# A change to a kernel

A Trainium2 kernel in raw Bass for eight cores. Each change is traced through the code before it is run; then its result is given, and at the end why.

## The inputs

From the reference program:

~~~python
D_MODEL = 2048
BATCH = 1
SEQ = 2048
DEPTH = 1
CHUNK = 64
N_META = 16
D_MIX = D_MODEL
HEAD_DIM = 64
D_ATTN = D_MIX // 2
N_HEADS = D_ATTN // HEAD_DIM
N_KV_HEADS = max(1, N_HEADS // 8)
Q_PER_KV = N_HEADS // N_KV_HEADS
D_KV = N_KV_HEADS * HEAD_DIM
WINDOW = 128
WINDOW_CHUNKS = WINDOW // CHUNK
D_POOL = D_MIX - D_ATTN
POOL_SIZES = (2, 4, 8, 16)
N_POOL_GROUPS = len(POOL_SIZES)
POOL_GROUP = D_POOL // N_POOL_GROUPS
D_IN = D_ATTN + 2 * D_KV + D_ATTN + 2 * D_POOL
ROPE_THETA = 10000.0
EPS = 1e-5
NEG = -1e30
kernel_name = "hybrid_swa_sink_pool_meta_block"
_drawn_inputs = setup_inputs
def setup_inputs(seed: int = 0) -> dict:
    key = jax.random.key(seed)
    ks = jax.random.split(key, 10)
    f32 = jnp.float32
    x = jax.random.normal(ks[0], (BATCH, SEQ, D_MODEL), f32)
    meta_tokens = jax.random.normal(ks[1], (N_META, D_MODEL), f32)
    norm_gain = 1.0 + 0.02 * jax.random.normal(ks[2], (DEPTH, D_MODEL), f32)
    w_in = jax.random.normal(ks[3], (DEPTH, D_MODEL, D_IN), f32) * D_MODEL ** -0.5
    attn_sinks = 0.5 * jax.random.normal(ks[4], (DEPTH, N_HEADS), f32)
    pool_w = jax.random.normal(ks[5], (DEPTH, N_POOL_GROUPS, POOL_GROUP, POOL_GROUP), f32) * POOL_GROUP ** -0.5
    pool_scale = 1.0 + 0.1 * jax.random.normal(ks[6], (DEPTH, D_POOL), f32)
    w_out = jax.random.normal(ks[7], (DEPTH, D_MIX, D_MODEL), f32) * D_MIX ** -0.5
    final_norm_gain = 1.0 + 0.02 * jax.random.normal(ks[8], (D_MODEL,), f32)
    return {"x": x, "meta_tokens": meta_tokens, "norm_gain": norm_gain, "w_in": w_in,
            "attn_sinks": attn_sinks, "pool_w": pool_w, "pool_scale": pool_scale,
            "w_out": w_out, "final_norm_gain": final_norm_gain}
def setup_inputs(seed=0):
    import zlib
    import numpy as np
    out = dict(_drawn_inputs(seed))
    spreads = {}
    factors = {'meta_tokens': 2.91, 'norm_gain': 5.422, 'attn_sinks': 8.0, 'final_norm_gain': 2.86}
    for name, (base, spread) in spreads.items():
        noise = np.random.default_rng([zlib.crc32(name.encode()), seed]).standard_normal(out[name].shape)
        drawn = base * np.exp(spread * noise) if base else spread * noise
        out[name] = __import__('jax').numpy.asarray(drawn.astype(out[name].dtype))
    for name, factor in factors.items():
        out[name] = (out[name] * factor).astype(out[name].dtype)
    return out
~~~

## The kernel

This version passes the check below. Parts that the changes do not touch are left out, as marked.

~~~python
from contextlib import ExitStack
import concourse.bass as bass
import numpy as np
from concourse import mybir
F32 = mybir.dt.float32
F32R = mybir.dt.float32r
ALU = mybir.AluOpType
ACT = mybir.ActivationFunctionType
AX_X = mybir.AxisListType.X
ts = bass.ts
CORES = 8
P = 128
D = 2048
KT = D // P
SEQ = 2048
TOK = SEQ // CORES
TILES = TOK // P
META = 16
CHUNK = 64
DH = 64
HALF = DH // 2
HEADS = 16
KVH = 2
PAIRS = HEADS // 2
PPK = PAIRS // KVH
BAND = 2 * CHUNK
KEYS = BAND + META
WINDOWS = TOK // CHUNK
D_ATTN = HEADS * DH
D_POOL = D - D_ATTN
GROUPS = 4
GROUP = D_POOL // GROUPS
HIST = 16
HALO = P
COLS = HALO + TOK
U0 = HALO - HIST
UCOLS = HIST + TOK
EPS = 1e-5
NEG = -1e30
BANK = 512
COL_Q, COL_K = 0, D_ATTN
COL_GA = D_ATTN + 2 * KVH * DH
COL_U = COL_GA + D_ATTN
COL_GP = COL_U + D_POOL
D_IN = COL_GP + D_POOL
UNIT = 1024
Q_UNITS = KT * BANK // UNIT
KV_COLS = 2 * KVH * DH
KV_UNITS = KT * KV_COLS // UNIT
U_TILES = D_POOL // P
U_UNITS = KT * P // UNIT
A_TILES = D_ATTN // P
GATES = D // P
OUTS = D // BANK
PAIRED = 2
FIRST = 2 * PAIRED
# ... lines 57 to 69 left out
SEQUENCE = _sequence()
UNITS = len(SEQUENCE)
AT = {u: n for n, u in enumerate(SEQUENCE)}
AT_Q1, AT_OUT = AT["q", 1, PAIRED], AT["out", 0, 0]
Q_BANKS = ((0, 1), (5, 7))
PW_AT = [AT["pw", w, 0] for w in range(2)]
U_END = [AT["u", j, U_UNITS - 1] for j in range(U_TILES)]
GATE_END = [AT["gate", j, U_UNITS - 1] for j in range(GATES)]
FEATURES = [(kind, j) for kind, j, i in SEQUENCE if kind in ("u", "gate") and i == 0]
FEATURE_NO = {f: m for m, f in enumerate(FEATURES)}
OUT_END = [AT["out", c, Q_UNITS - 1] for c in range(OUTS)]
HALO_STEP = 4
HALO_STEPS = KT // HALO_STEP
RAW_RING, W_RING = 3, 4
EARLY_RING = 7
EARLY = 6 * EARLY_RING
EXTRA = 4
LAST_SLOTS = W_RING + EXTRA
def slot_of(n):
    if n < AT_OUT:
        return n % W_RING
    i = (n - AT_OUT) % LAST_SLOTS
    return (AT_OUT + i) % W_RING if i < W_RING else i
def freed_by(n):
    if n < AT_OUT + W_RING:
        return n - W_RING + 1
    if n < AT_OUT + LAST_SLOTS:
        return AT_OUT
    return n - LAST_SLOTS + 1
def raw_slot(n):
    return n % EARLY_RING if n < EARLY else n % RAW_RING
def raw_use(n):
    if n < EARLY:
        return n // EARLY_RING
    return EARLY // EARLY_RING + n // RAW_RING - EARLY // RAW_RING
def raw_freed_by(n):
    if n < EARLY:
        return n - EARLY_RING + 1
    if n < EARLY + RAW_RING:
        return EARLY - EARLY_RING + raw_slot(n) + 1
    return n - RAW_RING + 1
def _split_times():
    times, done = [], FIRST
    for n in range(UNITS):
        ahead = W_RING - 1
        if n >= AT_OUT:
            ahead = min(LAST_SLOTS - 1, W_RING - 1 + (n - AT_OUT) // 2)
        end = min(UNITS, n + ahead + 1)
        times.append(range(done, end))
        done = max(done, end)
    return times
SPLITS_AT = _split_times()
HALO_SQUARES_AT = [AT["kv", 0, g] + 1 for g in range(HALO_STEPS)]
SQUARES_AT = [6 + i for i in range(KT // 2)]
ROTATE_AT = (AT["q", 0, Q_UNITS - 1] + 2, AT["q", 1, Q_UNITS - 1] + 1)
KV_END = AT["kv", 0, KV_UNITS - 1]
RSTD_AT = AT_Q1 + 2
RSTD_ROW_AT = AT_Q1 + 4
K_AT = AT_Q1 + 9
Q_AT = (AT_Q1 + 8, AT_Q1 + 13)
SCORES_AT = (30, 36, 44, 53)
HIGH_FIRST = 10
PROBS_AT = {(c, v): SCORES_AT[c] + 5 + 3 * v for c in range(WINDOWS) for v in range(KVH)}
ATTEND_AT = {(c, v): SCORES_AT[c] + 8 + 3 * v for c in range(WINDOWS) for v in range(KVH)}
PV_AT = [max(ATTEND_AT[c, KVH - 1], GATE_END[A_TILES - 1] + 2) + 1 for c in range(WINDOWS)]
MIX_AT = [max(PV_AT[2 * t + 1], SCORES_AT[-1] + 8) + 1 for t in range(TILES)]
POOLED_AT = [U_END[j] + 3 for j in range(U_TILES)]
POOLED_HIGH_AT = [POOLED_AT[j] if j < 4 else max(POOLED_AT[j], PW_AT[0] + 1) for j in range(U_TILES)]
X_SUMS = KT // 2 - 1 + HALO_STEPS - 1
SUM_ORDER = (("own", 1), ("halo", 1), ("own", 2), ("own", 3), ("halo", 2), ("own", 4), ("own", 5), ("own", 6),
             ("halo", 3), ("own", 7))
H_AT = [EARLY + 1 + 4 * i for i in range(2 * TILES)]
LAST_PIECES = [(0, slice(0, BANK)), (1, slice(0, BANK // 2)), (1, slice(BANK // 2, BANK))]
LAST_BANKS = (0, 1, 4)
LAST_PIECE = [max(i for i, (s, _) in enumerate(LAST_PIECES) if s == t) for t in range(TILES)]
PARTS = OUTS + 1
F_SUM, F_BASE, F_MS, F_RSTD = range(PARTS, PARTS + 4)
WARM_UP = 4
N_CONST = 6
def build(nc, x_t, x_halo_t, x_own, weights, gain, sinks, pool_scale, fgain, rope_c, ident_c, mask_c, out):
    ctx = ExitStack()
    with ctx:
        def sb(name, shape, dt=F32, where=ctx):
            return where.enter_context(nc.sbuf_tensor(name, shape, dt))
        def sem(name):
            return ctx.enter_context(nc.semaphore(name))
        raw = sb("raw", [P, RAW_RING, UNIT])
        w = sb("w", [P, W_RING, 2, UNIT], F32R)
        wh, wl = w[:, :, 0, :], w[:, :, 1, :]
        h = sb("h", [P, TILES, D])
        region = ExitStack()
        xw_h = sb("xw_h", [P, EXTRA, UNIT], F32R, region)
# ... lines 162 to 167 left out
        before = ExitStack()
# ... lines 169 to 189 left out
        h_squares = sb("h_squares", [P, TILES, 2, BANK])
# ... lines 191 to 207 left out
        VCOLS = (2 * KVH + 1) * DH
# ... lines 209 to 213 left out
        p_l = sb("p_l", [P, PPK * P], F32R)
        pm = sb("pm", [96, PPK * P], F32R)
        rstd_row = sb("rstd_row", [P, UCOLS])
        u_buf = sb("u_buf", [P, 2, UCOLS])
        s_a = sb("s_a", [P, UCOLS])
        s_b = sb("s_b", [P, UCOLS])
        dif = sb("dif", [P, 2, TOK])
        ident = sb("ident", [P, P])
        ident_r = sb("ident_r", [P, P], F32R)
        gain_c = sb("gain_c", [P, KT])
        pscale = sb("pscale", [P, U_TILES])
        sink_c = sb("sink_c", [P, PAIRS])
        mask = sb("mask", [P, 1])
        stat = sb("stat", [P, 2, 7, PAIRS])
        nrm = sb("nrm", [P, 2, 1 + TILES])
        fin = sb("fin", [P, TILES, PARTS + 4])
        half_c = sb("half_c", [P, 1 + TILES])
        ps = ctx.enter_context(nc.psum_tensor("ps", [P, 8, BANK], F32))
        gain_in, const_in, zeroed, ident_ready, h_in = (
            sem("gain_in"), sem("const_in"), sem("zeroed"), sem("ident_ready"), sem("h_in"))
        x_first = [sem(f"x_first{k}") for k in range(FIRST)]
        w_first = [sem(f"w_first{k}") for k in range(2 * FIRST)]
        x_in = [sem(f"x_in{i}") for i in range(KT // 2)]
        raw_in = [sem(f"raw_in{i}") for i in range(EARLY_RING)]
        w_high, w_low, unit_done, acc_done = sem("w_high"), sem("w_low"), sem("unit_done"), sem("acc_done")
        halo_in = [sem(f"halo_in{g}") for g in range(HALO_STEPS)]
        halo_hi, halo_lo, halo_sq = sem("halo_hi"), sem("halo_lo"), sem("halo_sq")
        half_high, half_low, x_hi, x_lo = sem("half_high"), sem("half_low"), sem("x_hi"), sem("x_lo")
        x_sums, x_ms, rstd_ready = sem("x_sums"), sem("x_ms"), sem("rstd_ready")
        x_sq_act, rstd_wide, rstd_tp, rstd_ev = sem("x_sq_act"), sem("rstd_wide"), sem("rstd_tp"), sem("rstd_ev")
        q_evac, q_chain, q_rot, q_hi, q_lo, q_tp, q_ev_a, q_ev_v = (
            sem("q_evac"), sem("q_chain"), sem("q_rot"), sem("q_hi"), sem("q_lo"), sem("q_tp"), sem("q_ev_a"),
            sem("q_ev_v"))
        kv_halves, kv_evac, k_chain, k_rot, k_tp, k_hi, k_lo = (
            sem("kv_halves"), sem("kv_evac"), sem("k_chain"), sem("k_rot"), sem("k_tp"), sem("k_hi"), sem("k_lo"))
        v_moved, v_hi, v_lo = sem("v_moved"), sem("v_hi"), sem("v_lo")
        f_evac, u_sum, dif_ready, dif_hi, dif_lo = (
            sem("f_evac"), sem("u_sum"), sem("dif_ready"), sem("dif_hi"), sem("dif_lo"))
        y_evac, g_halves = sem("y_evac"), sem("g_halves")
        s_done, s_chain, max_ready, exp_done, r_ready, p_norm = (
            sem("s_done"), sem("s_chain"), sem("max_ready"), sem("exp_done"), sem("r_ready"), sem("p_norm"))
        p_tp, pm_hi, pt_hi, pt_lo, pv_done, pv_evac = (
            sem("p_tp"), sem("pm_hi"), sem("pt_hi"), sem("pt_lo"), sem("pv_done"), sem("pv_evac"))
        g_tanh, g_silu, att_hi, att_lo, mix_f, mix_hi, mix_lo = (
            sem("g_tanh"), sem("g_silu"), sem("att_hi"), sem("att_lo"), sem("mix_f"), sem("mix_hi"), sem("mix_lo"))
        fg_in, h_sum, h_sq, h_gain = sem("fg_in"), sem("h_sum"), sem("h_sq"), sem("h_gain")
        f_sum, f_base, f_ms, f_r, out_a, out_v, stored = (
            sem("f_sum"), sem("f_base"), sem("f_ms"), sem("f_r"), sem("out_a"), sem("out_v"), sem("stored"))
        rstd_b = sq[:].rearrange("p s c -> p (s c)")[:, 0:COLS].rearrange("p (t c) -> p t c", c=P)
        def out_bank(c, t):
            return 2 * ((c + 1) % 2) + t
        def prob(c):
            return (prob_a, prob_b)[c % 2]
        def fin_at(t, i):
            return fin[:, t, i:i + 1]
        def heads(ap, n):
            return ap.rearrange("p (h d) -> p h d", h=n)
        early_raw = h[:].rearrange("p t (s c) -> p (t s) c", c=UNIT)
        def first_unit(k, g):
            return 2 * (k // 2) + g
        def raw_buf(n):
            i = raw_slot(n)
            return raw[:, i, :] if i < RAW_RING else early_raw[:, i - RAW_RING, :]
        def split_slot(n, base, extra):
            s = slot_of(n)
            return base[:, s, :] if s < W_RING else extra[:, s - W_RING, :]
        def history(j):
            return 2 << (j // 2)
        def pool_tile_sums(j):
            return sum(i // 2 + 1 for i in range(j + 1))
        def v_blocks(ap):
            return ap[..., DH:VCOLS].rearrange("p w (v d) -> p w v d", v=KVH)[..., 0:DH]
        def pad_v(v, first):
            return v[:].rearrange("p (t c) d -> p t c d", c=2)[:, :, first, :]
        def meta_v(v, row):
            return v[row:row + META, DH:VCOLS].rearrange("p (v d) -> p v d", v=KVH)[:, :, 0:DH]
        def key_parts(kwin):
            by_chunk = kwin[:].rearrange("p (t c) v k -> p c v t k", c=2)
            for v in range(KVH):
                for c in range(2):
                    lo = CHUNK * (c + 1)
                    yield (by_chunk[:, c, v, :, 0:BAND],
                           ps[:, 6 + v, lo:lo + TILES * P].rearrange("p (t k) -> p t k", t=TILES))
            for v in range(KVH):
                yield kwin[:, :, v, BAND:KEYS], ps[:, 6 + v, 0:META].unsqueeze(1).broadcast_to([P, WINDOWS, META])
        block = ctx.enter_context(nc.Block())
        @block.sync
        def _(sp):
            def load(n):
                if n >= EARLY_RING:
                    sp.wait_ge(w_low, raw_freed_by(n))
                sp.dma_start(raw_buf(n), weights[n]).then_inc(raw_in[raw_slot(n)], 16)
# ... lines 306 to 322 left out
            for n in range(AT_Q1, UNITS):
                load(n)
                if n in H_AT:
# ... lines 326 to 328 left out
                    cols = ts(half, D // 2)
                    sp.dma_start(h[:, t, cols], x_own[t, :, cols]).then_inc(h_in, 16)
                if n == AT_OUT:
                    sp.wait_ge(s_done, WINDOWS)
                    sp.dma_start(fg[:], fgain.broadcast_to([P, D])).then_inc(fg_in, 16)
            for t in range(TILES):
                for i, (scaled, c) in enumerate(((out_v, 2), (out_a, 0), (out_v, 3), (out_a, 1))):
                    sp.wait_ge(scaled, 2 * t + i // 2 + 1)
                    sp.dma_start(out[ts(t, P), ts(c, BANK)], h[:, t, ts(c, BANK)]).then_inc(stored, 16)
            sp.wait_ge(stored, 16 * OUTS * TILES)
        @block.gpsimd
        def _(pool):
# ... lines 341 to 343 left out
            for done, (rows, i) in enumerate(SUM_ORDER):
                if done:
                    pool.wait_ge(x_sums, done)
                if rows == "own":
                    pool.wait_ge(x_sq_act, i + 1)
                    first = xt[:, 0:2, :] if i == 1 else sq_sum[:]
                    nc.gpsimd.tensor_tensor(sq_sum[:], first, xt[:, 2 * i:2 * i + 2, :], ALU.add).then_inc(x_sums, 1)
                else:
                    pool.wait_ge(halo_sq, i + 1)
# ... lines 353 to 363 left out
            def window_sums(j):
# ... lines 365 to 368 left out
                for k in range(j // 2 + 1):
                    d = 1 << k
                    if k > 0:
                        pool.wait_ge(u_sum, (pool_tile_sums(j - 1) if j else 0) + k)
                    dst = (s_a, s_b)[k % 2]
                    nc.gpsimd.tensor_tensor(dst[:, lo + d:UCOLS], src[:, lo:UCOLS - d], src[:, lo + d:UCOLS],
                                            ALU.add).then_inc(u_sum, 1)
                    src, lo = dst, lo + d
            def divide(c):
                pool.wait_ge(r_ready, c + 1)
                for v in range(KVH):
                    js = slice(PPK * v, PPK * (v + 1))
                    nc.gpsimd.tensor_tensor(
                        prob(c)[:, js, :], prob(c)[:, js, :],
                        stat[:, c % 2, 5, js].unsqueeze(2).broadcast_to([P, PPK, KEYS]), ALU.mult).then_inc(p_norm, 1)
            for n in range(UNITS):
                for c in range(WINDOWS):
                    if n == SCORES_AT[c] + 3:
                        divide(c)
                for j in range(U_TILES):
                    if n == U_END[j] + 1:
                        window_sums(j)
            pool.wait_ge(fg_in, 16)
            for c in range(OUTS - 1):
                for t in range(TILES):
                    pool.wait_ge(h_sq, TILES * c + t + 1)
                    nc.gpsimd.tensor_tensor(h[:, t, ts(c, BANK)], h[:, t, ts(c, BANK)], fg[:, ts(c, BANK)], ALU.mult
                                            ).then_inc(h_gain, 1)
            for t in range(TILES):
                pool.wait_ge(f_ms, t + 1)
                nc.gpsimd.tensor_tensor(fin_at(t, F_RSTD), fin_at(t, F_MS), half_c[:, 0:1],
                                        ALU.pow).then_inc(f_r, 1)
        @block.scalar
        def _(act):
            def copy(dst, src, scale=1.0):
                return nc.scalar.activation(dst, src, ACT.Copy, scale=scale)
            def split(n):
                kind, a, i = SEQUENCE[n]
                if kind == "q" and a == 0:
                    input_high(2 * i)
                    input_high(2 * i + 1)
                if kind == "kv":
                    halo_high(i)
                act.wait_ge(raw_in[raw_slot(n)], 16 * (raw_use(n) + (raw_slot(n) >= FIRST)))
                if n >= W_RING:
                    act.wait_ge(unit_done, freed_by(n))
                copy(split_slot(n, wh, xw_h), raw_buf(n)).then_inc(w_high, 1)
            def input_high(k):
                if k < FIRST:
                    act.wait_ge(x_first[k], 16)
                else:
                    act.wait_ge(x_in[k // 2], 16)
                copy(act_h[:, k, HALO:COLS], xt[:, k, :], gain_c[:, k:k + 1]).then_inc(x_hi, 1)
            def halo_high(g):
                act.wait_ge(halo_in[g], 16)
                for k in range(HALO_STEP * g, HALO_STEP * (g + 1)):
                    copy(act_h[:, k, 0:HALO], halo_t[:, k, :], gain_c[:, k:k + 1]).then_inc(halo_hi, 1)
            def halo_squares(g):
                act.wait_ge(halo_lo, HALO_STEP * (g + 1))
                here = halo_t[:, ts(g, HALO_STEP), :]
                nc.scalar.activation(here, here, ACT.Square).then_inc(halo_sq, 1)
            def squares(i):
                act.wait_ge(x_lo, 2 * i + 2)
                here = xt[:, 2 * i:2 * i + 2, :]
                nc.scalar.activation(here, here, ACT.Square).then_inc(x_sq_act, 1)
            def group_done(n, t, earlier):
                if t < TILES - 1:
                    act.wait_ge(acc_done, earlier + 1)
                else:
                    act.wait_ge(unit_done, n + 1)
            def queries(g):
                for t in range(TILES):
                    group_done(AT["q", g, Q_UNITS - 1], t, 0 if g == 0 else 3)
                    copy(q_tok[:, t, ts(g, BANK)], ps[:, Q_BANKS[g][t], :]).then_inc(q_evac, 1)
            def queries_high(g):
                act.wait_ge(q_rot, g + 1)
                if g > 0:
                    act.wait_ge(q_tp, TILES * g)
                act.wait_ge(rstd_ready, 1)
                for t in range(TILES):
                    copy(qhl[:, t, :, 0, :], q_tok[:, t, ts(g, BANK)].rearrange("p (h d) -> p h d", d=DH),
                         nrm[:, 1, 1 + t:2 + t]).then_inc(q_hi, 1)
            def queries_t(g):
                for t in range(TILES):
                    act.wait_ge(q_tp, TILES * g + t + 1)
                    copy(q_t[:, t, :, 8 * g:8 * g + 4, :].rearrange("p x h c -> p h x c"),
                         ps[:, 2 + 2 * t, :].rearrange("p (h x c) -> p h x c", h=4, x=2)).then_inc(q_ev_a, 1)
            def keys_values():
                act.wait_ge(rstd_ready, 1)
                for t in range(1 + TILES):
                    act.wait_ge(kv_halves, t + 1)
                    copy(kv_tok[:, t, :], kv_tok[:, t, :], nrm[:, 1, t:t + 1]).then_inc(kv_evac, 1)
            def values():
                act.wait_ge(kv_evac, 1 + TILES)
                v_tok = kv_tok[:, :, KVH * DH:KV_COLS]
                copy(v_raw[0:CHUNK, :, :], v_tok[CHUNK:P, 0:TILES, :]).then_inc(v_moved, 1)
                copy(v_raw[CHUNK:P, :, :], v_tok[0:CHUNK, 1:1 + TILES, :]).then_inc(v_moved, 1)
            def values_high():
                act.wait_ge(zeroed, 7)
                act.wait_ge(v_moved, 2)
                v_tok = kv_tok[:, :, KVH * DH:KV_COLS]
                copy(v_blocks(pad_v(v_h, 0)), v_raw[:].rearrange("p t (v d) -> p t v d", v=KVH)).then_inc(v_hi, 1)
                copy(v_blocks(pad_v(v_h, 1)), v_tok[:, 1:1 + TILES, :].rearrange("p t (v d) -> p t v d", v=KVH)
                     ).then_inc(v_hi, 1)
                for r in (0, 32):
                    copy(meta_v(vm, r), heads(v_tok[0:META, 0, :], KVH)).then_inc(v_hi, 1)
            def keys_high():
                act.wait_ge(k_tp, 1)
                for dst, src in key_parts(kwin_h):
                    last = copy(dst, src)
                last.then_inc(k_hi, 1)
            def pooled_high(j):
                act.wait_ge(dif_ready, j + 1)
                if j >= 4:
                    act.wait_ge(unit_done, PW_AT[0] + 1)
                copy(dif_h[:, j % 4, :], dif[:, j % 2, :]).then_inc(dif_hi, 1)
            def pooled_out(w):
                act.wait_ge(unit_done, PW_AT[w] + 1)
                act.wait_ge(const_in, 16 * N_CONST)
                for j in range(4 * w, 4 * w + 4):
                    copy(mixed[:, PAIRS + j, :], ps[:, 2 + (j // 2) % 2, ts(j % 2, TOK)], pscale[:, j:j + 1]
                         ).then_inc(y_evac, 1)
            def exponentials(c):
                st = stat[:, c % 2]
                act.wait_ge(max_ready, c + 1)
                if c > 1:
                    act.wait_ge(p_tp, KVH * (c - 1))
                for j in range(PAIRS):
                    nc.scalar.activation(prob(c)[:, j, :], ps[:, 2 + j // 3, KEYS * (j % 3):KEYS * (j % 3 + 1)], ACT.Exp,
                                         scale=DH ** -0.5, bias=st[:, 1, j:j + 1], accum_out=st[:, 2, j:j + 1])
                nc.scalar.activation(st[:, 4, :], st[:, 3, :], ACT.Exp).then_inc(exp_done, 1)
            def probs_high(c, v):
                n = c * KVH + v
                act.wait_ge(p_tp, n + 1)
                if n > 0:
                    act.wait_ge(pv_done, n)
                copy(pm[0:META, :], ps[0:META, 6, :]).then_inc(pm_hi, 1)
                copy(p_h[:], ps[:, 5, :]).then_inc(pt_hi, 1)
                act.wait_ge(pm_hi, 2 * n + 1)
                copy(pm[64:64 + META, :], pm[0:META, :].bitcast(F32)).then_inc(pm_hi, 1)
            def gate_tanh(j):
                act.wait_ge(f_evac, FEATURE_NO["gate", j] + 1)
                if j >= 2:
                    act.wait_ge(g_silu, j - 1)
                src = mixed[:, j, :] if j < A_TILES else gate[:, j % 2, :]
                nc.scalar.activation(tanh[:, j % 2, :], src, ACT.Tanh, scale=0.5).then_inc(g_tanh, 1)
            def attention_high(t):
                act.wait_ge(s_done, WINDOWS)
                act.wait_ge(pv_evac, 2 * (t + 1))
                copy(mix_h[:, 0:PAIRS, ts(t, P)], mixed[:, 0:PAIRS, ts(t, P)]).then_inc(att_hi, 1)
            def pool_mix_high(j):
                act.wait_ge(s_done, WINDOWS)
                act.wait_ge(mix_f, j - A_TILES + 1)
                copy(mix_h[:, j, :], mixed[:, j, :]).then_inc(mix_hi, 1)
            def sum_squares(c, t):
                act.wait_ge(h_sum, TILES * c + t + 1)
                if c > 0:
                    act.wait_ge(h_sq, TILES * (c - 1) + t + 1)
                nc.scalar.activation(h_squares[:, t, 0, :], h[:, t, ts(c, BANK)], ACT.Square, accum_out=fin[:, t, c:c + 1]
                                     ).then_inc(h_sq, 1)
            act.dma_start(gain_c[:], gain).then_inc(gain_in, 16)
            act.wait_ge(zeroed, 1)
# ... lines 531 to 538 left out
            for n in range(UNITS):
# ... lines 540 to 547 left out
                if n == AT["q", 0, Q_UNITS - 1] + 1:
                    queries(0)
                    act.wait_ge(const_in, 16 * N_CONST)
                    copy(ident_r[:], ident[:]).then_inc(ident_ready, 1)
                if n == RSTD_AT + 1:
                    keys_values()
# ... lines 554 to 577 left out
                    for v in range(KVH):
                        if n == PROBS_AT[c, v] + 1:
                            probs_high(c, v)
                for j in range(GATES):
                    if n == GATE_END[j] + 1:
                        gate_tanh(j)
                    if j >= A_TILES and n == GATE_END[j] + 3:
                        pool_mix_high(j)
                for t in range(TILES):
                    if n == MIX_AT[t]:
                        attention_high(t)
                for c in range(OUTS - 1):
                    if n == OUT_END[c] + 1:
                        for t in range(TILES):
                            sum_squares(c, t)
            for i, (t, cols) in enumerate(LAST_PIECES):
                c = OUTS - 1
                m = TILES * c + i
                act.wait_ge(h_sum, m + 1)
                part = c + sum(s == t for s, _ in LAST_PIECES[:i])
                nc.scalar.activation(h_squares[:, t, 1, cols], h[:, t, ts(c, BANK)][:, cols], ACT.Square,
                                     accum_out=fin_at(t, part)).then_inc(h_sq, 1)
                if i < LAST_PIECE[t]:
                    continue
                act.wait_ge(h_gain, TILES * (OUTS // 2 - 1) + t + 1)
                act.wait_ge(f_r, t + 1)
                for c in range(OUTS // 2):
                    copy(h[:, t, ts(c, BANK)], h[:, t, ts(c, BANK)], fin_at(t, F_RSTD)).then_inc(out_a, 1)
        @block.vector
        def _(dve):
            tt, tsc, stt = nc.vector.tensor_tensor, nc.vector.tensor_scalar, nc.vector.scalar_tensor_tensor
            def split(n):
                kind, a, i = SEQUENCE[n]
                if kind == "q" and a == 0:
                    input_low(2 * i)
                    input_low(2 * i + 1)
                if kind == "kv":
                    halo_low(i)
                dve.wait_ge(w_high, n + 1)
                tt(split_slot(n, wl, xw_l), raw_buf(n), split_slot(n, wh, xw_h).bitcast(F32), ALU.subtract
                   ).then_inc(w_low, 1)
            def input_low(k):
                dve.wait_ge(x_hi, k + 1)
                stt(act_l[:, k, HALO:COLS], xt[:, k, :], gain_c[:, k:k + 1], act_h[:, k, HALO:COLS].bitcast(F32), ALU.mult,
                    ALU.subtract).then_inc(x_lo, 1)
            def halo_low(g):
                for k in range(HALO_STEP * g, HALO_STEP * (g + 1)):
                    dve.wait_ge(halo_hi, k + 1)
                    stt(act_l[:, k, 0:HALO], halo_t[:, k, :], gain_c[:, k:k + 1], act_h[:, k, 0:HALO].bitcast(F32),
                        ALU.mult, ALU.subtract).then_inc(halo_lo, 1)
            def keys_values():
                for t in range(1 + TILES):
                    if t < TILES:
                        dve.wait_ge(acc_done, 2 + t)
                    else:
                        dve.wait_ge(unit_done, KV_END + 1)
                    nc.vector.tensor_reduce(kv_tok[:, t, :], ps[:, 2 + t, :].rearrange("p (s c) -> p c s", s=2), AX_X,
                                            ALU.add).then_inc(kv_halves, 1)
            def mean_squares():
                dve.wait_ge(x_sums, X_SUMS + 1)
                tsc(nrm[:, 0, :], ps[:, 6, 0:2 * (1 + TILES)].rearrange("p (t s) -> p t s", s=2)[:, :, 0], 1.0 / D, EPS,
                    ALU.mult, ALU.add).then_inc(x_ms, 1)
            def rotate_queries(g):
                dve.wait_ge(const_in, 16 * N_CONST)
# ... lines 642 to 647 left out
                def table(i, n):
                    return rope[:, 1:1 + TILES, ts(i, HALF)].unsqueeze(2).broadcast_to([P, TILES, n, HALF])
                tt(r5[:, :, :, 0, :], q5[:, :, :, 1, :], table(1, 8), ALU.mult).then_inc(q_chain, 1)
                tt(r5[:, :, :, 1, :], q5[:, :, :, 0, :], table(2, 8), ALU.mult).then_inc(q_chain, 1)
                q4 = q.rearrange("p t (g d) -> p t g d", d=HALF)
                dve.wait_ge(q_chain, 3 * g + 2)
                tt(q4, q4, table(0, 16), ALU.mult).then_inc(q_chain, 1)
                dve.wait_ge(q_chain, 3 * g + 3)
                tt(q, q, q_sin[:], ALU.add).then_inc(q_rot, 1)
            def queries_low(g):
                for t in range(TILES):
                    dve.wait_ge(q_hi, TILES * g + t + 1)
                    stt(qhl[:, t, :, 1, :], q_tok[:, t, ts(g, BANK)].rearrange("p (h d) -> p h d", d=DH),
                        nrm[:, 1, 1 + t:2 + t], qhl[:, t, :, 0, :].bitcast(F32), ALU.mult, ALU.subtract
                        ).then_inc(q_lo, 1)
            def queries_t(g):
                for t in range(TILES):
                    dve.wait_ge(q_tp, TILES * g + t + 1)
                    nc.vector.tensor_copy(q_t[:, t, :, 8 * g + 4:8 * g + 8, :].rearrange("p x h c -> p h x c"),
                                          ps[:, 3 + 2 * t, :].rearrange("p (h x c) -> p h x c", h=4, x=2)
                                          ).then_inc(q_ev_v, 1)
            def rotate_keys():
# ... lines 670 to 674 left out
                def table(i, m):
                    return rope[:, :, ts(i, HALF)].unsqueeze(2).broadcast_to([P, n, m, HALF])
                tt(k_cos[:].rearrange("p t (g d) -> p t g d", d=HALF), k.rearrange("p t (g d) -> p t g d", d=HALF),
                   table(0, 2 * KVH), ALU.mult).then_inc(k_chain, 1)
                tt(r5[:, :, :, 0, :], k5[:, :, :, 1, :], table(1, KVH), ALU.mult).then_inc(k_chain, 1)
                tt(r5[:, :, :, 1, :], k5[:, :, :, 0, :], table(2, KVH), ALU.mult).then_inc(k_chain, 1)
                dve.wait_ge(k_chain, 3)
                for s in range(2):
# ... lines 683 to 685 left out
            def values_low():
                dve.wait_ge(v_hi, 4)
                v_tok = kv_tok[:, :, KVH * DH:KV_COLS]
                tt(v_blocks(pad_v(v_l, 0)), v_raw[:].rearrange("p t (v d) -> p t v d", v=KVH),
                   v_blocks(pad_v(v_h, 0)).bitcast(F32), ALU.subtract)
                tt(v_blocks(pad_v(v_l, 1)), v_tok[:, 1:1 + TILES, :].rearrange("p t (v d) -> p t v d", v=KVH),
                   v_blocks(pad_v(v_h, 1)).bitcast(F32), ALU.subtract).then_inc(v_lo, 1)
                tt(meta_v(vm, 64), heads(v_tok[0:META, 0, :], KVH), meta_v(vm, 0).bitcast(F32), ALU.subtract
                   ).then_inc(v_lo, 1)
            def keys_low():
                dve.wait_ge(k_hi, 1)
                for (dst, src), (high, _) in zip(key_parts(kwin_l), key_parts(kwin_h)):
                    last = tt(dst, src, high.bitcast(F32), ALU.subtract)
                last.then_inc(k_lo, 1)
# ... lines 700 to 719 left out
            def pooled(j):
                steps = j // 2 + 1
                dve.wait_ge(u_sum, pool_tile_sums(j))
                if j >= 2:
                    dve.wait_ge(dif_lo, j - 1)
                stt(dif[:, j % 2, :], (s_a, s_b)[(steps - 1) % 2][:, HIST:UCOLS], 1.0 / (1 << steps),
                    u_buf[:, j % 2, HIST:UCOLS], ALU.mult, ALU.subtract).then_inc(dif_ready, 1)
            def pooled_low(j):
                dve.wait_ge(dif_hi, j + 1)
                tt(dif_l[:, j % 4, :], dif[:, j % 2, :], dif_h[:, j % 4, :].bitcast(F32), ALU.subtract
                   ).then_inc(dif_lo, 1)
# ... lines 731 to 750 left out
            def sums(c):
                st = stat[:, c % 2]
                dve.wait_ge(exp_done, c + 1)
                tt(st[:, 2, :], st[:, 2, :], st[:, 4, :], ALU.add).then_inc(s_chain, 1)
                dve.wait_ge(s_chain, 3 * (c + 1) + 1)
                nc.vector.reciprocal(st[:, 5, :], st[:, 2, :]).then_inc(r_ready, 1)
            def probs_low(c, v):
                n = c * KVH + v
                dve.wait_ge(pm_hi, 2 * n + 1)
                tt(pm[32:32 + META, :], ps[0:META, 6, :], pm[0:META, :].bitcast(F32), ALU.subtract)
                dve.wait_ge(pt_hi, n + 1)
                tt(p_l[:], ps[:, 5, :], p_h[:].bitcast(F32), ALU.subtract).then_inc(pt_lo, 1)
            def silu(j):
                dve.wait_ge(g_tanh, j + 1)
                g = mixed[:, j, :] if j < A_TILES else gate[:, j % 2, :]
                stt(g, tanh[:, j % 2, :], 1.0, g, ALU.add, ALU.mult).then_inc(g_silu, 1)
                if j >= A_TILES:
                    dve.wait_ge(g_silu, j + 1)
                    dve.wait_ge(y_evac, j - A_TILES + 1)
                    m = mixed[:, j, :]
                    stt(m, m, 0.5, g, ALU.mult, ALU.mult).then_inc(mix_f, 1)
            def pool_mix_low(j):
                dve.wait_ge(mix_hi, j - A_TILES + 1)
                tt(mix_l[:, j, :], mixed[:, j, :], mix_h[:, j, :].bitcast(F32), ALU.subtract).then_inc(mix_lo, 1)
            def attended(c):
                dve.wait_ge(pv_done, KVH * (c + 1))
                dve.wait_ge(g_silu, A_TILES)
                m = mixed[:, 0:PAIRS, ts(c, CHUNK)]
                stt(m, heads(ps[:, 7, :], PAIRS), 0.5, m, ALU.mult, ALU.mult).then_inc(pv_evac, 1)
            def attention_low(t):
                dve.wait_ge(att_hi, t + 1)
                tt(mix_l[:, 0:PAIRS, ts(t, P)], mixed[:, 0:PAIRS, ts(t, P)], mix_h[:, 0:PAIRS, ts(t, P)].bitcast(F32),
                   ALU.subtract).then_inc(att_lo, 1)
            def residual(c, t):
                if t < TILES - 1:
                    dve.wait_ge(acc_done, 5 + c)
                else:
                    dve.wait_ge(unit_done, OUT_END[c] + 1)
                dve.wait_ge(h_in, 16 * 2 * TILES)
                cols = h[:, t, ts(c, BANK)]
                tt(cols, ps[:, out_bank(c, t), :], cols, ALU.add).then_inc(h_sum, 1)
            dve.wait_ge(gain_in, 16)
            for k in range(FIRST):
# ... lines 794 to 841 left out
                        silu(j)
                    if j >= A_TILES and n == GATE_END[j] + 4:
                        pool_mix_low(j)
                for c in range(WINDOWS):
                    if n == PV_AT[c]:
                        attended(c)
                for t in range(TILES):
                    if n == MIX_AT[t] + 1:
                        attention_low(t)
                for c in range(OUTS - 1):
                    if n == OUT_END[c] + 1:
                        for t in range(TILES):
                            residual(c, t)
            for i, (t, cols) in enumerate(LAST_PIECES):
                c = OUTS - 1
                if i < len(LAST_PIECES) - 1:
                    dve.wait_ge(acc_done, 5 + c + i)
                else:
                    dve.wait_ge(unit_done, UNITS)
                mine = h[:, t, ts(c, BANK)][:, cols]
                tt(mine, ps[:, LAST_BANKS[i], cols], mine, ALU.add).then_inc(h_sum, 1)
                if i < LAST_PIECE[t]:
                    continue
                m = TILES * c + i
                n = c + sum(s == t for s, _ in LAST_PIECES[:i])
                dve.wait_ge(h_sq, m)
                nc.vector.tensor_reduce(fin_at(t, F_SUM), fin[:, t, 0:n], AX_X, ALU.add).then_inc(f_sum, 1)
                dve.wait_ge(f_sum, t + 1)
                tsc(fin_at(t, F_BASE), fin_at(t, F_SUM), 1.0 / D, EPS, ALU.mult, ALU.add).then_inc(f_base, 1)
                dve.wait_ge(f_base, t + 1)
                dve.wait_ge(h_sq, m + 1)
                stt(fin_at(t, F_MS), fin_at(t, n), 1.0 / D, fin_at(t, F_BASE), ALU.mult, ALU.add).then_inc(f_ms, 1)
                dve.wait_ge(h_gain, TILES * (OUTS - 2) + t + 1)
                dve.wait_ge(f_r, t + 1)
                r = fin_at(t, F_RSTD)
                third, last = ts(OUTS - 2, BANK), ts(OUTS - 1, BANK)
                tsc(h[:, t, third], h[:, t, third], r, None, ALU.mult).then_inc(out_v, 1)
                stt(h[:, t, last], h[:, t, last], r, fg[:, last], ALU.mult, ALU.mult).then_inc(out_v, 1)
        @block.tensor
        def _(pe):
            mm, tp = nc.tensor.matmul, nc.tensor.transpose
            def parts(out_ap, x_h, x_l, y_h, y_l, first, last):
                mm(out_ap, x_l, y_h, start=first, stop=False)
                mm(out_ap, x_h, y_h, start=False, stop=False)
                return mm(out_ap, x_h, y_l, start=False, stop=last)
            def unit(n, cols):
                return (split_slot(n, wh, xw_h).rearrange("p (k n) -> p k n", n=cols),
                        split_slot(n, wl, xw_l).rearrange("p (k n) -> p k n", n=cols))
            def token_tile(n, i, cols, bank, x_h, x_l, part=slice(None)):
                u_h, u_l = unit(n, cols)
                kn = UNIT // cols
                for kk in range(kn):
                    k = kn * i + kk
                    last = parts(ps[:, bank, 0:cols][:, part], x_h(k), x_l(k), u_h[:, kk, part], u_l[:, kk, part], k == 0,
                                 k == KT - 1)
                return last
            def early_unit(n, i, cols, banks, x_h, x_l, low_at=0):
# ... lines 899 to 907 left out
                for t, bank in enumerate(banks):
                    for kk in range(kn):
                        last = mm(ps[:, bank, low_at:low_at + cols], x_h(kn * i + kk, t), u_l[:, kk, :],
                                  start=False, stop=False)
                last.then_inc(unit_done, 1)
            def token_unit(n, i, cols, banks, x_h, x_l, free):
                if n < HIGH_FIRST:
# ... lines 915 to 917 left out
                for t, bank in enumerate(banks):
# ... lines 919 to 921 left out
                    if t == len(banks) - 1:
                        last.then_inc(unit_done, 1)
                    elif (i + 1) * UNIT == KT * cols:
                        last.then_inc(acc_done, 1)
            def key_value_unit(n, i):
# ... lines 927 to 932 left out
                for t in range(1 + TILES):
# ... lines 934 to 939 left out
                    if t == TILES:
                        last.then_inc(unit_done, 1)
                    elif i == KV_UNITS - 1:
                        last.then_inc(acc_done, 1)
            def own(a):
                return lambda k, t: a[:, k, HALO + P * t:HALO + P * (t + 1)]
            def every(a):
                return lambda k, t: a[:, k, ts(t, P)]
            def mixes(a):
                return lambda k, t: a[:, k, ts(t, P)]
            def first_units():
                for k in range(FIRST):
                    half = k % 2
                    for g in range(2):
# ... lines 954 to 966 left out
                        if half == 1:
                            last.then_inc(unit_done, 1)
            def gate_parts(bank, k, w_h, w_l):
                mm(ps[:, bank, :], w_h, act[:, k, :, HALO:COLS], start=k == 0, stop=False)
                return mm(ps[:, bank, 0:TOK], w_l, act_h[:, k, HALO:COLS], start=False, stop=k == KT - 1)
# ... lines 972 to 989 left out
            def sums_of_squares():
                pe.wait_ge(zeroed, 3)
                pe.wait_ge(x_sums, X_SUMS)
                for s in range(HALO_STEP):
                    mm(ps[:, 6, 0:2], halo_sum[:, s, :], ones[:, 0:2], start=s == 0, stop=s == HALO_STEP - 1)
                for t in range(TILES):
                    for s in range(2):
                        last = mm(ps[:, 6, ts(1 + t, 2)], sq_sum[:, s, ts(t, P)], ones[:, 0:2], start=s == 0, stop=s == 1)
                last.then_inc(x_sums, 1)
            def pool_products(w):
                n = PW_AT[w]
                pe.wait_ge(w_low, n + 1)
                pe.wait_ge(dif_lo, 4 * (w + 1))
                pe.wait_ge(exp_done, sum(a < n for a in SCORES_AT))
                u_h, u_l = unit(n, GROUP)
                for j in range(4):
                    g, f = divmod(j, 2)
                    for k in range(2):
                        last = parts(ps[:, 2 + g, ts(f, TOK)], u_h[:, 2 * g + k, ts(f, P)], u_l[:, 2 * g + k, ts(f, P)],
                                     dif_h[:, 2 * g + k, :], dif_l[:, 2 * g + k, :], k == 0, k == 1)
                last.then_inc(unit_done, 1)
# ... lines 1011 to 1024 left out
            def keys():
                pe.wait_ge(k_rot, 1)
                pe.wait_ge(ident_ready, 1)
                pe.wait_ge(rstd_ev, 1)
                pe.wait_ge(q_evac, 2 * TILES)
                for v in range(KVH):
                    for t in range(1 + TILES):
                        last = tp(ps[:, 6 + v, ts(t, P)], k_twice[:, t, v, :, :].rearrange("p s d -> p (s d)"), ident[:])
                last.then_inc(k_tp, 1)
# ... lines 1034 to 1047 left out
            def probs(c, v):
                n = c * KVH + v
                pe.wait_ge(p_norm, n + 1)
                if n > 0:
                    pe.wait_ge(pt_lo, n)
                    pe.wait_ge(pm_hi, 2 * n)
                for j in range(PPK):
                    tp(ps[:, 5, ts(j, P)], prob(c)[:, PPK * v + j, 0:BAND], ident[:])
                for j in range(PPK):
                    last = tp(ps[0:META, 6, ts(j, P)], prob(c)[:, PPK * v + j, BAND:KEYS], ident[:])
                last.then_inc(p_tp, 1)
# ... lines 1059 to 1070 left out
                    def half(p, rows=P):
                        return p[0:rows, :].rearrange("p (j a c) -> p j a c", a=2, c=CHUNK)[:, :, a, :]
# ... lines 1073 to 1098 left out
            def out_free(c, t):
                if c == 0:
                    pe.wait_ge(y_evac, U_TILES)
                elif c == 1:
                    pe.wait_ge(f_evac, len(FEATURES) - 1 + t)
                else:
                    pe.wait_ge(h_sum, TILES * (c - 2) + t + 1)
# ... lines 1106 to 1145 left out
def _rope_tables():
    inv = (1.0 / (np.float32(10000.0) ** (np.arange(HALF, dtype=np.float32) * np.float32(2.0 / DH)))).astype(np.float32)
    tables = []
    for core in range(CORES):
        own = META + TOK * core + np.arange(TOK)
        before = np.maximum(own[0] - CHUNK + np.arange(CHUNK), 0)
        halo = np.concatenate([np.arange(META), np.zeros(HALO - META - CHUNK, np.int64), before])
        ang = np.concatenate([halo, own]).astype(np.float32)[:, None] * inv[None, :]
        c, s = np.cos(ang).astype(np.float32), np.sin(ang).astype(np.float32)
        table = np.concatenate([c, -s, s], axis=1).reshape(1 + TILES, P, 3 * HALF)
        tables.append(np.ascontiguousarray(table.transpose(1, 0, 2)))
    return tables
# ... lines 1158 to 1177 left out
def kernel(x, meta_tokens, norm_gain, w_in, attn_sinks, pool_w, pool_scale, w_out, final_norm_gain):
# ... lines 1179 to 1189 left out
    ident = np.eye(P, dtype=np.float32)
    in_maps = []
    for core in range(CORES):
        fill = [meta] * ((HALO - META - CHUNK) // META)
        before = [xs[TOK * core - CHUNK:TOK * core]] if core else [meta] * (CHUNK // META)
        halo = np.concatenate([meta, *fill, *before])
        own = xs[TOK * core:TOK * (core + 1)]
# ... lines 1197 to 1206 left out
    aps = [nc.dram_tensor(n, a.shape, mybir.dt.from_np(a.dtype), kind="ExternalInput").ap()
           for n, a in in_maps[0].items()]
    out = nc.dram_tensor("out", (TOK, D), F32, kind="ExternalOutput").ap()
# ... lines 1210 to 1213 left out
~~~

## The check

Each version is built for the chip and then run in the instruction-level simulator with its race detector on. The run must end, and the outputs must be finite and agree with the reference within bounds. A version can fail by a data race, a semaphore race, a deadlock, NaN or inf, wrong values, a read of memory that it has not written, or a refusal by the build. The simulator fills memory that was never written with NaN and refuses most reads of bytes that still belong to an earlier tile.

## Change 1, to the kernel above

~~~diff
--- before.py
+++ after.py
@@ -143,7 +143,7 @@
 LAST_BANKS = (0, 1, 4)
 LAST_PIECE = [max(i for i, (s, _) in enumerate(LAST_PIECES) if s == t) for t in range(TILES)]
 PARTS = OUTS + 1
-F_SUM, F_BASE, F_MS, F_RSTD = range(PARTS, PARTS + 4)
+F_SUM, F_BASE, F_MS, F_ROOT, F_RSTD = range(PARTS, PARTS + 5)
 WARM_UP = 4
 N_CONST = 6
 def build(nc, x_t, x_halo_t, x_own, weights, gain, sinks, pool_scale, fgain, rope_c, ident_c, mask_c, out):
@@ -226,7 +226,7 @@
         mask = sb("mask", [P, 1])
         stat = sb("stat", [P, 2, 7, PAIRS])
         nrm = sb("nrm", [P, 2, 1 + TILES])
-        fin = sb("fin", [P, TILES, PARTS + 4])
+        fin = sb("fin", [P, TILES, PARTS + 5])
         half_c = sb("half_c", [P, 1 + TILES])
         ps = ctx.enter_context(nc.psum_tensor("ps", [P, 8, BANK], F32))
         gain_in, const_in, zeroed, ident_ready, h_in = (
@@ -259,6 +259,7 @@
         fg_in, h_sum, h_sq, h_gain = sem("fg_in"), sem("h_sum"), sem("h_sq"), sem("h_gain")
         f_sum, f_base, f_ms, f_r, out_a, out_v, stored = (
             sem("f_sum"), sem("f_base"), sem("f_ms"), sem("f_r"), sem("out_a"), sem("out_v"), sem("stored"))
+        own_sq, f_root = sem("own_sq"), sem("f_root")
         rstd_b = sq[:].rearrange("p s c -> p (s c)")[:, 0:COLS].rearrange("p (t c) -> p t c", c=P)
         def out_bank(c, t):
             return 2 * ((c + 1) % 2) + t
@@ -394,7 +395,7 @@
                     pool.wait_ge(h_sq, TILES * c + t + 1)
                     nc.gpsimd.tensor_tensor(h[:, t, ts(c, BANK)], h[:, t, ts(c, BANK)], fg[:, ts(c, BANK)], ALU.mult
                                             ).then_inc(h_gain, 1)
-            for t in range(TILES):
+            for t in range(TILES - 1):
                 pool.wait_ge(f_ms, t + 1)
                 nc.gpsimd.tensor_tensor(fin_at(t, F_RSTD), fin_at(t, F_MS), half_c[:, 0:1],
                                         ALU.pow).then_inc(f_r, 1)
@@ -590,13 +591,20 @@
                     if n == OUT_END[c] + 1:
                         for t in range(TILES):
                             sum_squares(c, t)
+                if n == OUT_END[0] + 1:
+                    nc.scalar.activation(h_squares[:, 1, 1, 0:1], ident[:, 0:1], ACT.Sqrt)
             for i, (t, cols) in enumerate(LAST_PIECES):
                 c = OUTS - 1
                 m = TILES * c + i
-                act.wait_ge(h_sum, m + 1)
-                part = c + sum(s == t for s, _ in LAST_PIECES[:i])
-                nc.scalar.activation(h_squares[:, t, 1, cols], h[:, t, ts(c, BANK)][:, cols], ACT.Square,
-                                     accum_out=fin_at(t, part)).then_inc(h_sq, 1)
+                if i < len(LAST_PIECES) - 1:
+                    act.wait_ge(h_sum, m + 1)
+                    part = c + sum(s == t for s, _ in LAST_PIECES[:i])
+                    nc.scalar.activation(h_squares[:, t, 1, cols], h[:, t, ts(c, BANK)][:, cols], ACT.Square,
+                                         accum_out=fin_at(t, part)).then_inc(h_sq, 1)
+                else:
+                    act.wait_ge(own_sq, 1)
+                    nc.scalar.activation(fin_at(t, F_ROOT), fin_at(t, OUTS), ACT.Sqrt, scale=1.0 / D,
+                                         bias=fin_at(t, F_BASE)).then_inc(f_root, 1)
                 if i < LAST_PIECE[t]:
                     continue
                 act.wait_ge(h_gain, TILES * (OUTS // 2 - 1) + t + 1)
@@ -854,23 +862,33 @@
                             residual(c, t)
             for i, (t, cols) in enumerate(LAST_PIECES):
                 c = OUTS - 1
+                m = TILES * c + i
+                mine, own = h[:, t, ts(c, BANK)][:, cols], ps[:, LAST_BANKS[i], cols]
                 if i < len(LAST_PIECES) - 1:
                     dve.wait_ge(acc_done, 5 + c + i)
+                    tt(mine, own, mine, ALU.add).then_inc(h_sum, 1)
+                    if i < LAST_PIECE[t]:
+                        continue
+                    dve.wait_ge(h_sq, m)
+                    nc.vector.tensor_reduce(fin_at(t, F_SUM), fin[:, t, 0:c], AX_X, ALU.add).then_inc(f_sum, 1)
+                    dve.wait_ge(f_sum, t + 1)
+                    tsc(fin_at(t, F_BASE), fin_at(t, F_SUM), 1.0 / D, EPS, ALU.mult, ALU.add).then_inc(f_base, 1)
+                    dve.wait_ge(f_base, t + 1)
+                    dve.wait_ge(h_sq, m + 1)
+                    stt(fin_at(t, F_MS), fin_at(t, c), 1.0 / D, fin_at(t, F_BASE), ALU.mult, ALU.add).then_inc(f_ms, 1)
                 else:
+                    dve.wait_ge(h_sq, m)
+                    nc.vector.tensor_reduce(fin_at(t, F_SUM), fin[:, t, 0:OUTS], AX_X, ALU.add).then_inc(f_sum, 1)
+                    dve.wait_ge(f_sum, t + 1)
+                    tsc(fin_at(t, F_BASE), fin_at(t, F_SUM), 1.0 / D, EPS, ALU.mult, ALU.add).then_inc(f_base, 1)
+                    dve.wait_ge(f_base, t + 1)
                     dve.wait_ge(unit_done, UNITS)
-                mine = h[:, t, ts(c, BANK)][:, cols]
-                tt(mine, ps[:, LAST_BANKS[i], cols], mine, ALU.add).then_inc(h_sum, 1)
-                if i < LAST_PIECE[t]:
-                    continue
-                m = TILES * c + i
-                n = c + sum(s == t for s, _ in LAST_PIECES[:i])
-                dve.wait_ge(h_sq, m)
-                nc.vector.tensor_reduce(fin_at(t, F_SUM), fin[:, t, 0:n], AX_X, ALU.add).then_inc(f_sum, 1)
-                dve.wait_ge(f_sum, t + 1)
-                tsc(fin_at(t, F_BASE), fin_at(t, F_SUM), 1.0 / D, EPS, ALU.mult, ALU.add).then_inc(f_base, 1)
-                dve.wait_ge(f_base, t + 1)
-                dve.wait_ge(h_sq, m + 1)
-                stt(fin_at(t, F_MS), fin_at(t, n), 1.0 / D, fin_at(t, F_BASE), ALU.mult, ALU.add).then_inc(f_ms, 1)
+                    tt(mine, own, mine, ALU.add).then_inc(h_sum, 1)
+                    dve.wait_ge(h_sum, m + 1)
+                    stt(h_squares[:, t, 0, cols], mine, 1.0, mine, ALU.mult, ALU.mult, accum_out=fin_at(t, OUTS)
+                        ).then_inc(own_sq, 1)
+                    dve.wait_ge(f_root, 1)
+                    nc.vector.reciprocal(fin_at(t, F_RSTD), fin_at(t, F_ROOT)).then_inc(f_r, 1)
                 dve.wait_ge(h_gain, TILES * (OUTS - 2) + t + 1)
                 dve.wait_ge(f_r, t + 1)
                 r = fin_at(t, F_RSTD)
~~~

### Trace

**Step 1. The hunks in order.**
- Constants: `F_ROOT` goes in before `F_RSTD`. `PARTS` = 5, so F_SUM..F_RSTD = 5, 6, 7, 8, 9.
- `fin` widens from 9 to 10 columns per tile.
- Two semaphores are added, `own_sq` and `f_root`.
- GpSimd: the `pow` loop now covers only t = 0.
- ScalarE, unit loop: an extra `Sqrt` of `ident[:, 0:1]` into `h_squares[:, 1, 1, 0:1]`, with no increment.
- ScalarE, last pieces: pieces 0 and 1 still square. Piece 2 becomes a `Sqrt` of `fin_at(1, 4)` into `F_ROOT`.
- VectorE, last pieces: piece 0 keeps the old chain. Piece 2 forms its base early, squares its own 256 columns with `accum_out`, and takes the reciprocal into `F_RSTD`.

**Step 2. Indices of `fin`.** `LAST_PIECES` is (0, 0:512), (1, 0:256), (1, 256:512), so `LAST_PIECE` = [0, 2]. Tile 0 has partial sums in columns 0, 1, 2 (c = 0..2) and 3 (piece 0). Tile 1 has 0..2, then 3 from piece 1 (part = 3 + 0), then 4 from piece 2, now written by VectorE as `fin_at(t, OUTS)`. For piece 0, `fin[:, t, 0:c]` is columns 0..2 and `fin_at(t, c)` is column 3. For piece 2, `fin[:, t, 0:OUTS]` is columns 0..3. Every part enters once, and index 9 is inside width 10. The growth is 8 bytes per partition, and a space total cannot be formed from the printed lines.

**Step 3. Counts of `h_sq`.** `sum_squares` raises it to 6, piece 0 to 7, piece 1 to 8. Piece 2 no longer raises it to 9. Who waits for 9? Formerly VectorE's `h_sq, m + 1` at i = 2. In the new code that line sits only in the first branch, where it runs at i = 0 with m + 1 = 7. The piece 2 branch waits for m = 8. GpSimd waits for at most 6. No wait is stranded.

**Step 4. The chain of tile 0.** VectorE waits `acc_done` 8, adds (`h_sum` 7), waits `h_sq` 6, reduces (`f_sum` 1), forms the base (`f_base` 1), waits `h_sq` 7, writes `F_MS` (`f_ms` 1). GpSimd then raises `f_r` to 1, and VectorE goes on to wait `h_gain` 5 and `f_r` 1. This is the old order.

**Step 5. The chain of tile 1, looking for a cycle.** At i = 1 VectorE waits `acc_done` 9, adds (`h_sum` 8) and continues, since 1 < `LAST_PIECE[1]`. ScalarE waits `h_sum` 8, squares, `h_sq` 8. At i = 2 VectorE waits `h_sq` 8, reduces, waits `f_sum` 2, forms the base, waits `f_base` 2, then `unit_done` UNITS, adds (`h_sum` 6 + 3 = 9), waits `h_sum` 9, squares (`own_sq` 1). ScalarE waits `own_sq` 1 and raises `f_root` to 1. VectorE takes the reciprocal and `f_r` becomes 2. ScalarE waits `h_gain` 4 and `f_r` 2 only after issuing the `Sqrt`. Does ScalarE block earlier, on tile 0's `f_r` 1? That comes from GpSimd and needs only piece 0's square, which ScalarE has already issued. No cycle appears.

**Step 6. Can two engines' increments of `f_r` meet one wait?** GpSimd makes the first and VectorE the second. VectorE passes `dve.wait_ge(f_r, t + 1)` with t = 0 before starting piece 1, so its increment follows GpSimd's. ScalarE's wait for 1 comes before its piece 1 square, and VectorE needs that square (`h_sq` 8) before the reciprocal. So the wait for 1 has passed before the second increment, and the wait for 2 needs both. `own_sq` and `f_root` each have one increment. The question closes.

**Step 7. The unmarked `Sqrt`.** Its input `ident` is ready because ScalarE passed `const_in` at 16 * `N_CONST` when it made `ident_r`. The values are 0 and 1, so the root is finite. Its output is column 0 of `h_squares[:, 1, 1, :]`, which piece 1's square later overwrites (columns 0:256). Is that pair of writes on one engine ordered? `sum_squares(1, t)` is issued after the `Sqrt`. `sum_squares(2, t)` waits `TILES * (c - 1) + t + 1` = 3 and 4, raised by the c = 1 squares. ScalarE's queue is strict FIFO, as the Trainium skill's PSUM page says, so a later ScalarE instruction's completion covers the `Sqrt`. Piece 1 follows those waits, which closes the overwrite.

**Step 8. Could those bytes hold a buffer of a closed region?** The allocation lines are partly left out. The `Sqrt` comes after `sum_squares(0, 1)`, whose wait `h_sum` 2 follows `OUT_END[0]`. By then the output projection has run on the finished mix, and neighbouring half [1, 0] is already being written. The printed lines show no remaining reader.

**Step 9. VectorE's scratch `h_squares[:, 1, 0, 256:512]`.** Earlier writers are ScalarE's `sum_squares(0..2, 1)`, the last of which is `h_sq` 6. VectorE has waited for 8. ScalarE's piece 1 writes the other half, index 1. No overlap is unordered.

**Step 10. Reads and legality in the new VectorE square.** Both inputs are `mine` in SBUF from partition 0, so they start in one quadrant. The add that wrote `mine` is covered by `h_sum` 9. The products are x * 1.0 * x. Whether this instruction's accumulator adds from zero rests on the builder; the Trainium skill does not give its reduce operation, although it lists accumulator outputs for VectorE. With a sum the value is right. `own_sq` hangs on that instruction.

**Step 11. The final `Sqrt`.** It computes sqrt(`fin[4]` / D + `F_BASE`), with `F_BASE` = (sum of columns 0..3) / D + EPS. The base was complete when VectorE passed `f_base` 2, ahead of `own_sq`. The [P, 1] bias is fp32 in SBUF, as ScalarE takes. The Trainium skill's ScalarE page recommends a `Sqrt` followed or preceded by VectorE's reciprocal for a reciprocal root, and its measured root error of 58 ULP is small. The reciprocal reads `F_ROOT` after `f_root`, and both scalers read `F_RSTD` after `f_r` 2. The table is selected in the build.

**Step 12. Overwrites of `h`.** VectorE's last scaling of columns 3 comes after piece 1's ScalarE read (`h_sq` 8) and after its own square (`f_root` follows `own_sq`). ScalarE scales columns 0 and 1 after `h_gain` 4. VectorE scales column 2 after `h_gain` 6. The stores still get two `out_a` and two `out_v` per tile.

**Step 13. Weighing.** No race, cycle or stale read follows from the printed lines. The riskiest new access is the unmarked `Sqrt` write that piece 1 overwrites, closed by `act.wait_ge(h_sq, TILES * (c - 1) + t + 1)` at c = 2. What remains open is the accumulator form of the VectorE square, and the forecast is a pass.

Verdict before the run: it passes the check (chance of passing: 84 in 100).

### Result

The version passed the check. It also gave the right result on a Trainium2 chip.

## Why change 1 passed

A near version failed with a data race:

~~~text
PsumBankConflict: PSUM bank conflict (core 0): Activation READ(ps) and the earlier DVE READ(ps) both use PSUM bank 4, partitions 0-31, and nothing orders them: the earlier instruction is DVE instruction #333 and engine Activation is only synchronized with DVE instructions through #330.
[cut]
~~~

From that version to this one (the hunks that bear on the fault; 4 others are left out):

~~~diff
--- before.py
+++ after.py
@@ -609,12 +603,7 @@
                                          accum_out=fin_at(t, part)).then_inc(h_sq, 1)
                 else:
-                    act.wait_ge(res_sq, 1)
-                    act.wait_ge(unit_done, UNITS)
-                    nc.scalar.activation(h_squares[:, t, 1, cols], ps[:, LAST_BANKS[i], cols], ACT.Square,
-                                         accum_out=fin_at(t, F_OWN)).then_inc(own_sq, 1)
                     act.wait_ge(own_sq, 1)
-                    act.wait_ge(f_rest, 1)
-                    nc.scalar.activation(fin_at(t, F_ROOT), fin_at(t, F_OWN), ACT.Sqrt, scale=1.0 / D,
-                                         bias=fin_at(t, F_MS)).then_inc(f_root, 1)
+                    nc.scalar.activation(fin_at(t, F_ROOT), fin_at(t, OUTS), ACT.Sqrt, scale=1.0 / D,
+                                         bias=fin_at(t, F_BASE)).then_inc(f_root, 1)
                 if i < LAST_PIECE[t]:
                     continue
@@ -890,19 +879,15 @@
                 else:
                     dve.wait_ge(h_sq, m)
-                    dve.wait_ge(res_sq, 1)
-                    nc.vector.tensor_reduce(fin_at(t, F_SUM), fin[:, t, 0:OUTS + 1], AX_X, ALU.add).then_inc(f_sum, 1)
+                    nc.vector.tensor_reduce(fin_at(t, F_SUM), fin[:, t, 0:OUTS], AX_X, ALU.add).then_inc(f_sum, 1)
                     dve.wait_ge(f_sum, t + 1)
                     tsc(fin_at(t, F_BASE), fin_at(t, F_SUM), 1.0 / D, EPS, ALU.mult, ALU.add).then_inc(f_base, 1)
                     dve.wait_ge(f_base, t + 1)
                     dve.wait_ge(unit_done, UNITS)
-                    stt(h_squares[:, t, 0, cols], own, 2.0, mine, ALU.mult, ALU.mult, accum_out=fin_at(t, F_CROSS)
-                        ).then_inc(f_cross, 1)
-                    dve.wait_ge(f_cross, 1)
-                    stt(fin_at(t, F_MS), fin_at(t, F_CROSS), 1.0 / D, fin_at(t, F_BASE), ALU.mult, ALU.add
-                        ).then_inc(f_rest, 1)
                     tt(mine, own, mine, ALU.add).then_inc(h_sum, 1)
+                    dve.wait_ge(h_sum, m + 1)
+                    stt(h_squares[:, t, 0, cols], mine, 1.0, mine, ALU.mult, ALU.mult, accum_out=fin_at(t, OUTS)
+                        ).then_inc(own_sq, 1)
                     dve.wait_ge(f_root, 1)
                     nc.vector.reciprocal(fin_at(t, F_RSTD), fin_at(t, F_ROOT)).then_inc(f_r, 1)
-                    dve.wait_ge(h_sum, m + 1)
                 dve.wait_ge(h_gain, TILES * (OUTS - 2) + t + 1)
                 dve.wait_ge(f_r, t + 1)
~~~

The riskiest place is the tail's read of PSUM bank 4. `LAST_BANKS` is (0, 1, 4), so piece 2's product lies there. In the near version, one count, `wait_ge(unit_done, UNITS)`, released both engines onto that bank: ScalarE squared `ps[:, LAST_BANKS[i], cols]`, while VectorE read `own` in the cross product and again in the add. ScalarE's other waits, `res_sq`, which VectorE also awaits before those reads, and `h_sum` from piece 1, cover none of those VectorE reads. The message names DVE #333, with ScalarE synchronized only through #330. #333 is likely the cross product, three compute instructions after piece 1's add. The rule comes from the message and the Trainium skill's PSUM page: two engines may not access one bank and quadrant at once, reads against reads included.

The passing version keeps a single reader. Only VectorE's `tt(mine, own, mine, ALU.add)` touches bank 4 after the last matmul. ScalarE then takes `fin_at(t, OUTS)` from SBUF, behind `act.wait_ge(own_sq, 1)`. VectorE's square reads `mine`, after `dve.wait_ge(h_sum, m + 1)` (9). The root returns through `f_root` before the reciprocal. The near version was not run on a chip; this version ran there correctly.

The trace in hindsight. The pass was reached without the decisive check: no step asks which engines read PSUM bank 4 in the tail. Step 10 traces the new square's inputs to SBUF and step 11 the root's to `fin`, which implies it, but step 13 names the unmarked `Sqrt` write as riskiest.

Step 11 is false in "a `Sqrt` followed or preceded by VectorE's reciprocal": the ScalarE page gives only the reciprocal followed by a `Sqrt`. Its 58 ULP was measured on inputs in [1,2) only.

The recounted values of `h_sq`, `h_sum`, `f_r`, `acc_done` and `h_gain` agree. The result settles step 10's doubt: the accumulator form builds and gives right values, also on the chip. Step 8 rested partly on left-out allocation lines.

To carry over. When a tail calculation is split between ScalarE and VectorE, list which engine reads each PSUM bank after the last matmul: a shared wait on the matmul does not order two readers of one bank and quadrant.
